# A change to a kernel

A Trainium2 kernel in Tile. Each change is traced through the code before it is run; then its result is given, and at the end why.

## The inputs

From the reference program:

~~~python
D_MODEL = 1024
BATCH = 1
SEQ = 512
DEPTH = 2
CHUNK = 64
N_MIXERS = 2
N_A_LAYERS = (DEPTH + 1) // 2
N_B_LAYERS = DEPTH // 2
PLE_DIM = 256
FFN_HIDDEN = 2816
ML_HEADS = 4
ML_DQK = D_MODEL // 4
ML_DV = D_MODEL // 2
ML_INNER = ML_HEADS * ML_DV
ML_QK = ML_HEADS * ML_DQK
ML_CONV = 4
ML_IN_COLS = 2 * ML_QK + 2 * ML_INNER + 2 * ML_HEADS
GM_BLOCK = 128
GM_GROUPS = 8
GM_WIDTH = 2 * D_MODEL
GM_GDIM = GM_WIDTH // GM_GROUPS
DN_ALPHA = (2.0 * DEPTH) ** 0.25
DN_BETA = (8.0 * DEPTH) ** -0.25
LN_EPS = 1e-5
kernel_name = 'hybrid_mlstm_gmlp_macaron_deepnorm'
_drawn_inputs = setup_inputs
def setup_inputs(seed: int = 0) -> dict:
    key = jax.random.key(seed)
    ks = jax.random.split(key, 32)
    nrm = lambda k, shape: jax.random.normal(k, shape, jnp.float32)
    D, F = D_MODEL, FFN_HIDDEN
    ml_b_in = 0.02 * nrm(ks[8], (N_A_LAYERS, ML_IN_COLS))
    ml_b_in = ml_b_in.at[:, -ML_HEADS:].add(jnp.linspace(3.0, 6.0, ML_HEADS, dtype=jnp.float32))
    return {
        'x': nrm(ks[0], (BATCH, SEQ, D)),
        'p': nrm(ks[1], (DEPTH, BATCH, SEQ, PLE_DIM)),
        'ln_g': 1.0 + 0.02 * nrm(ks[2], (DEPTH, 4, D)),
        'ln_b': 0.02 * nrm(ks[3], (DEPTH, 4, D)),
        'ffn1_wgu': nrm(ks[4], (DEPTH, D, 2 * F)) * D ** -0.5,
        'ffn1_wd': nrm(ks[5], (DEPTH, F, D)) * (F ** -0.5 * DN_BETA),
        'ffn2_wgu': nrm(ks[6], (DEPTH, D, 2 * F)) * D ** -0.5,
        'ffn2_wd': nrm(ks[7], (DEPTH, F, D)) * (F ** -0.5 * DN_BETA),
        'ml_w_in': nrm(ks[9], (N_A_LAYERS, D, ML_IN_COLS)) * D ** -0.5,
        'ml_b_in': ml_b_in,
        'ml_conv': nrm(ks[10], (N_A_LAYERS, ML_CONV, 2 * ML_QK)) * ML_CONV ** -0.5,
        'ml_norm_g': 1.0 + 0.02 * nrm(ks[11], (N_A_LAYERS, ML_INNER)),
        'ml_w_out': nrm(ks[12], (N_A_LAYERS, ML_INNER, D)) * (ML_INNER ** -0.5 * DN_BETA),
        'gm_w_in': nrm(ks[13], (N_B_LAYERS, D, 2 * GM_WIDTH)) * D ** -0.5,
        'gm_b_in': 0.02 * nrm(ks[14], (N_B_LAYERS, 2 * GM_WIDTH)),
        'gm_vn_g': 1.0 + 0.02 * nrm(ks[15], (N_B_LAYERS, GM_WIDTH)),
        'gm_vn_b': 0.02 * nrm(ks[16], (N_B_LAYERS, GM_WIDTH)),
        'gm_ws': nrm(ks[17], (N_B_LAYERS, GM_GROUPS, GM_BLOCK, GM_BLOCK)) * GM_BLOCK ** -0.5,
        'gm_bs': 1.0 + 0.02 * nrm(ks[18], (N_B_LAYERS, GM_GROUPS, GM_BLOCK)),
        'gm_w_out': nrm(ks[19], (N_B_LAYERS, GM_WIDTH, D)) * (GM_WIDTH ** -0.5 * DN_BETA),
        'ple_wp': nrm(ks[20], (DEPTH, PLE_DIM, D)) * (PLE_DIM ** -0.5 * DN_BETA),
        'ple_wg': nrm(ks[21], (DEPTH, D, D)) * D ** -0.5,
        'ple_bg': 0.02 * nrm(ks[22], (DEPTH, D)),
    }
def setup_inputs(seed=0):
    import zlib
    import numpy as np
    out = dict(_drawn_inputs(seed))
    spreads = {}
    factors = {'ml_norm_g': 23.067,
     'gm_b_in': 7.543,
     'gm_vn_g': 37.043,
     'gm_vn_b': 39.154,
     'gm_bs': 34.094,
     'ple_bg': 24.51}
    for name, (base, spread) in spreads.items():
        noise = np.random.default_rng([zlib.crc32(name.encode()), seed]).standard_normal(out[name].shape)
        drawn = base * np.exp(spread * noise) if base else spread * noise
        out[name] = __import__('jax').numpy.asarray(drawn.astype(out[name].dtype))
    for name, factor in factors.items():
        out[name] = (out[name] * factor).astype(out[name].dtype)
    return out
~~~

## The kernel

This version passes the check below.

~~~python
from collections import deque
from contextlib import ExitStack
import concourse.bass as bass
import concourse.tile as tile
from concourse import mybir
from concourse.masks import make_identity
from concourse._compat import with_exitstack
F32 = mybir.dt.float32
F32R = mybir.dt.float32r
AF = mybir.ActivationFunctionType
OP = mybir.AluOpType
PSUM = bass.MemoryType.PSUM
DRAM = bass.MemoryType.DRAM
P = 128
D = 1024
KB = D // P
SEQ = 512
TB = SEQ // P
DEPTH = 2
HID = 2816
HB = HID // P
HEADS = 4
DQK = 256
DV = 512
QK = HEADS * DQK
INNER = HEADS * DV
HV = DV // 2
CONV = 4
GW = 2 * D
GRP = 8
PLE = 256
ALPHA = (2.0 * DEPTH) ** 0.25
EPS = 1e-5
NEG = -1e30
RAW_BUFS = 3
W_BUFS = 6
class Weights:
    def __init__(self, nc, raw_pool, split_pool):
        self.nc, self.raw_pool = nc, raw_pool
        self.pools = {"main": split_pool, "rows": None}
        self.loads, self.order = [], []
        self.left, self.raws = [], []
        self.next_split = 0
        self.ready = deque()
        self.free = {"main": W_BUFS, "rows": 0, "none": 0}
        self.held = []
    def add(self, *loads, kind="main"):
        first = len(self.loads)
        self.loads.extend(ap for ap, _ in loads)
        self.left.extend(len(views) for _, views in loads)
        for i in range(len(loads[0][1])):
            self.order.extend((first + j, views[i], kind) for j, (_, views) in enumerate(loads))
    def load(self):
        j = len(self.raws)
        if j >= len(self.loads) or (j >= RAW_BUFS and self.left[j - RAW_BUFS]):
            return False
        ap = self.loads[j]
        _, a, b = ap.shape
        raw = self.raw_pool.tile([P, 2048], F32, name="wraw", tag="wraw")
        raw = raw[:, :a * b].rearrange("p (a b) -> p a b", a=a)
        parts = 2 if j == 0 else 1
        for i in range(parts):
            s = slice(i * a // parts, (i + 1) * a // parts)
            self.nc.sync.dma_start(raw[:, s], ap[:, s])
        self.raws.append(raw)
        return True
    def fill(self, most=1000, low=None):
        while most and self.next_split < len(self.order):
            j, view, kind = self.order[self.next_split]
            if not self.free[kind]:
                return
            while len(self.raws) <= j:
                self.load()
            raw = self.raws[j][view]
            shape = list(raw.shape)
            hi = self.pools[kind].tile(shape, F32R, name="whi", tag="whi")
            lo = self.pools[kind].tile(shape, F32R, name="wlo", tag="wlo")
            parts = 2 if self.next_split == 0 else 1
            for i in range(parts):
                s = slice(i * shape[1] // parts, (i + 1) * shape[1] // parts)
                self.nc.scalar.activation(hi[:, s], raw[:, s], AF.Copy)
                (low or self.nc.vector).tensor_sub(lo[:, s], raw[:, s], hi[:, s].bitcast(F32))
            self.ready.append((hi, lo))
            self.free[kind] -= 1
            self.next_split += 1
            self.left[j] -= 1
            most -= 1
            while self.load():
                pass
    def take(self):
        while not self.ready:
            self.refill()
        return self.ready.popleft()
    def release(self, n=1, kind="main", later=False, low=None):
        if later:
            self.held.extend([kind] * n)
        else:
            self.free[kind] += n
            self.fill(low=low)
    def refill(self, n=1):
        for kind in self.held[:n]:
            self.free[kind] += 1
        del self.held[:n]
        self.fill()
    def open_rows(self, pool, n):
        self.pools["rows"], self.free["rows"] = pool, n
@with_exitstack
def hybrid_trunk(ctx: ExitStack, tc, x, p, ln_g, ln_b, ffn1_wgu, ffn1_wd, ffn2_wgu, ffn2_wd,
                 ml_w_in, ml_b_in, ml_conv, ml_norm_g, ml_w_out,
                 gm_w_in, gm_b_in, gm_vn_g, gm_vn_b, gm_ws, gm_bs, gm_w_out,
                 ple_wp, ple_wg, ple_bg, out):
    nc = tc.nc
    ctx.enter_context(tc.manual_schedule())
    const = ctx.enter_context(tc.tile_pool(name="const", bufs=1))
    raw_pool = ctx.enter_context(tc.tile_pool(name="raw", bufs=RAW_BUFS))
    split_pool = ctx.enter_context(tc.tile_pool(name="split", bufs=W_BUFS))
    act = ctx.enter_context(tc.tile_pool(name="act", bufs=1))
    tmp = ctx.enter_context(tc.tile_pool(name="tmp", bufs=4))
    small = ctx.enter_context(tc.tile_pool(name="small", bufs=4))
    ps_up = ctx.enter_context(tc.tile_pool(name="ps_up", bufs=4, space=PSUM))
    ps_dn = ctx.enter_context(tc.tile_pool(name="ps_dn", bufs=4, space=PSUM))
    dram = ctx.enter_context(tc.tile_pool(name="dram", bufs=1, space=DRAM))
    mm = nc.tensor.matmul
    vec, sca, pool = nc.vector, nc.scalar, nc.gpsimd
    def mm3(ps, st, mv, start, stop):
        mm(ps, st[0], mv[0], start=start, stop=False)
        mm(ps, st[0], mv[1], start=False, stop=False)
        mm(ps, st[1], mv[0], start=False, stop=stop)
    def split(hi, lo, src):
        sca.activation(hi, src, AF.Copy)
        vec.tensor_sub(lo, src, hi.bitcast(F32))
    def up_bank(name):
        return ps_up.tile([P, 512], F32, name=name, tag="up")
    def dn_bank(name):
        return ps_dn.tile([P, 512], F32, name=name, tag="dn")
    def tmp_tile(name):
        return tmp.tile([P, 512], F32, name=name, tag="tmp")
    def row_ap(src, offset, n):
        return bass.AP(tensor=src.tensor, offset=src.offset + offset, ap=[[0, P], [1, n]])
    W = Weights(nc, raw_pool, split_pool)
    cols2 = [(slice(None), slice(None), slice(0, P)), (slice(None), slice(None), slice(P, 2 * P))]
    rows2 = [(slice(None), slice(0, 1)), (slice(None), slice(1, 2))]
    half4 = [(slice(None), slice(0, 2)), (slice(None), slice(2, 4))]
    def kp(w):
        return w.rearrange("(kb p) c -> p kb c", p=P)
    def w_cols(w, c0):
        return kp(w)[:, :, c0:c0 + 2 * P]
    def add_pairs(w, a0, b0):
        W.add((w_cols(w, a0), cols2), (w_cols(w, b0), cols2))
    def add_rows(w, kb, n, kind="main"):
        for k in range(kb, kb + n, 2):
            W.add((kp(w)[:, k:k + 2, :], rows2), kind=kind)
    def add_wide(w, c0, kind="main"):
        for k in (0, 4):
            W.add((kp(w)[:, k:k + 4, c0:c0 + 512], half4), kind=kind)
    FFN_CHUNKS = [2, 4, 4, 4, 4, 4]
    def ffn_weights(wgu, wd):
        at = 0
        for c, n in enumerate(FFN_CHUNKS):
            for b in range(n):
                if at in (0, HB - 1):
                    for c0 in (at * P, HID + at * P):
                        W.add((kp(wgu)[:, :, c0:c0 + P], [slice(None)]))
                elif at % 2:
                    add_pairs(wgu, at * P, HID + at * P)
                at += 1
                if b == 0 and c:
                    add_rows(wd, at - 1 - FFN_CHUNKS[c - 1], FFN_CHUNKS[c - 1], "rows")
        add_rows(wd, at - FFN_CHUNKS[-1], FFN_CHUNKS[-1], "rows")
    def ml_weights():
        win, wout = ml_w_in[0], ml_w_out[0]
        def o_w(h):
            add_rows(wout, 4 * h, 4)
        for h in range(HEADS):
            W.add((w_cols(win, h * DQK), cols2))
            W.add((w_cols(win, QK + h * DQK), cols2))
            add_wide(win, 2 * QK + h * DV)
            z0 = 2 * QK + INNER + h * DV
            W.add((w_cols(win, z0), cols2))
            W.add((w_cols(win, z0 + 2 * P), cols2))
            if h:
                o_w(h - 1)
        o_w(HEADS - 1)
    def gm_weights():
        win, wout = gm_w_in[0], gm_w_out[0]
        for c in range(4):
            add_wide(win, GW + c * 512)
        for b in range(16):
            if b in (0, 15):
                W.add((kp(win)[:, :, b * P:(b + 1) * P], [slice(None)]))
            elif b % 2:
                W.add((w_cols(win, b * P), cols2))
            if b and b % 4 == 0:
                add_rows(wout, b - 4, 4)
        add_rows(wout, 12, 4)
    def ple_weights(i):
        add_rows(ple_wp[i], 0, 2)
        add_wide(ple_wg[i], 0)
        add_wide(ple_wg[i], 512, "rows")
    ffn_weights(ffn1_wgu[0], ffn1_wd[0])
    ml_weights()
    ffn_weights(ffn2_wgu[0], ffn2_wd[0])
    ple_weights(0)
    ffn_weights(ffn1_wgu[1], ffn1_wd[1])
    gm_weights()
    ffn_weights(ffn2_wgu[1], ffn2_wd[1])
    ple_weights(1)
    xt = act.tile([P, TB, D], F32, name="xt")
    xh = act.tile([P, KB, SEQ], F32R, name="xh")
    xl = act.tile([P, KB, SEQ], F32R, name="xl")
    nc.sync.dma_start(xt[:, 0], x[0, 0:P, :])
    W.load()
    nc.sync.dma_start(xt[:, 1], x[0, P:2 * P, :])
    W.load()
    for t in (2, 3):
        nc.sync.dma_start(xt[:, t], x[0, t * P:(t + 1) * P, :])
    W.load()
    ident = const.tile([P, P], F32, name="ident")
    make_identity(nc, ident)
    eps_pow = const.tile([P, 1], F32, name="eps_pow")
    vec.memset(eps_pow, -0.5)
    def xs(kb, t0, t1):
        return xh[:, kb, t0:t1], xl[:, kb, t0:t1]
    def turn_x(t, bank=dn_bank, halves=(0, 1)):
        for g in halves:
            ps = bank("xps").rearrange("p (k c) -> p k c", k=4)
            for k in range(4):
                kb = 4 * g + k
                nc.tensor.transpose(ps[:, k], xt[:, t, kb * P:(kb + 1) * P], ident)
            dst = (slice(None), slice(4 * g, 4 * g + 4), slice(t * P, (t + 1) * P))
            sca.activation(xh[dst], ps, AF.Copy)
            vec.tensor_sub(xl[dst], ps, xh[dst].bitcast(F32))
    NCOL = 160
    cols = const.tile([P, NCOL], F32, name="cols")
    col_at = {}
    def load_columns():
        srcs = [("conv", ml_conv[0].rearrange("j (a c) -> (j a) c", c=P)),
                ("b_qk", ml_b_in[0, :2 * QK].rearrange("(a c) -> a c", c=P)),
                ("b_z", ml_b_in[0, 2 * QK + INNER:2 * QK + 2 * INNER].rearrange("(a c) -> a c", c=P)),
                ("norm_g", ml_norm_g[0].rearrange("(a c) -> a c", c=P)),
                ("b_u", gm_b_in[0, :GW].rearrange("(a c) -> a c", c=P)),
                ("vn_g", gm_vn_g[0].rearrange("(a c) -> a c", c=P)),
                ("vn_b", gm_vn_b[0].rearrange("(a c) -> a c", c=P))]
        at, tiles = 0, []
        for name, ap in srcs:
            col_at[name] = at
            n = ap.shape[0]
            done = 0
            while done < n:
                t, r = divmod(at, P)
                if t == len(tiles):
                    tiles.append(tmp.tile([P, P], F32, name=f"prow{t}", tag="pad", bufs=3))
                m = min(n - done, P - r)
                nc.gpsimd.dma_start(tiles[t][r:r + m], ap[done:done + m])
                done += m
                at += m
        assert at == NCOL
        def turn():
            ps = dn_bank("colps")
            for t, rows in enumerate(tiles):
                m = min(P, NCOL - t * P)
                nc.tensor.transpose(ps[:, t * P:t * P + m], rows[:m], ident[:m, :m])
            vec.tensor_copy(cols, ps[:, :NCOL])
        return turn
    G = 2 * HEADS
    gw = const.tile([P, KB, 2, G], F32R, name="gw")
    gbias = const.tile([2 * G, 1], F32, name="gbias")
    tri = const.tile([P, P], F32, name="tri")
    ones_r = const.tile([P, P], F32R, name="ones_r")
    all_ones = ones_r.bitcast(F32)
    def load_gates():
        o = 2 * QK + 2 * INNER
        graw = small.tile([P, KB, 8], F32, name="graw", bufs=1)
        nc.gpsimd.dma_start(graw, kp(ml_w_in[0])[:, :, o:])
        vec.memset(gbias, 0.0)
        nc.gpsimd.dma_start(gbias[:G], ml_b_in[0, o:].rearrange("(a c) -> a c", c=1))
        def finish():
            vec.tensor_copy(gw[:, :, 0], graw)
            vec.tensor_sub(gw[:, :, 1], graw, gw[:, :, 0].bitcast(F32))
        vec.memset(all_ones, 1.0)
        pool.affine_select(out=tri, in_=all_ones, pattern=[[1, P]], compare_op=OP.is_ge, fill=0.0, base=0,
                           channel_multiplier=-1)
        return finish
    def col(name, i):
        c = col_at[name] + i
        return cols[:, c:c + 1]
    class Norm:
        def __init__(self, layer, k, out=None):
            self.out, self.st = out, {}
            self.g_bc = act.tile([P, D], F32, name="g_bc", tag="g_bc")
            self.b_bc = act.tile([P, D], F32, name="b_bc", tag="b_bc")
            o = (layer * 4 + k) * D
            sca.dma_start(self.g_bc, row_ap(ln_g, o, D))
            sca.dma_start(self.b_bc, row_ap(ln_b, o, D))
        def stats(self, t, i, n):
            if i == 0:
                self.st[t] = small.tile([P, n, 6], F32, name="st", tag=f"st{n}")
            vec.bn_stats(self.st[t][:, i], xt[:, t, i * D // n:(i + 1) * D // n])
        def apply(self, t, shared=False):
            y = xt[:, t]
            mv = small.tile([P, 2], F32, name="mv", tag="mv")
            vec.bn_aggr(mv, self.st[t])
            rs = small.tile([P, 2], F32, name="rs", tag="rs")
            vec.tensor_scalar(rs[:, 0:1], mv[:, 1:2], EPS, None, op0=OP.add)
            pool.tensor_tensor(rs[:, 1:2], rs[:, 0:1], eps_pow, op=OP.pow)
            mean, rstd = mv[:, 0:1], rs[:, 1:2]
            halves = [slice(0, 512), slice(512, D)]
            if shared:
                c = halves.pop()
                vec.tensor_scalar(y[:, c], y[:, c], mean, rstd, op0=OP.subtract, op1=OP.mult)
                pool.tensor_mul(y[:, c], y[:, c], self.g_bc[:, c])
                pool.tensor_add(y[:, c], y[:, c], self.b_bc[:, c])
            for c in halves:
                vec.scalar_tensor_tensor(y[:, c], y[:, c], mean, self.g_bc[:, c], op0=OP.subtract, op1=OP.mult)
                vec.scalar_tensor_tensor(y[:, c], y[:, c], rstd, self.b_bc[:, c], op0=OP.mult, op1=OP.add)
                if self.out is not None:
                    nc.sync.dma_start(self.out[0, t * P:(t + 1) * P, c], y[:, c])
    def residual(t, half, ps, first):
        dst = xt[:, t, half * 512:(half + 1) * 512]
        if first:
            vec.scalar_tensor_tensor(dst, dst, ALPHA, ps, op0=OP.mult, op1=OP.add)
        else:
            vec.tensor_add(dst, dst, ps)
    hooks = []
    def run_hook():
        if hooks:
            hooks.pop(0)()
    def last_turn():
        turn_x(TB - 1, halves=(1,))
        W.refill(4)
    def set_hooks():
        hooks.extend([lambda: turn_x(TB - 2, halves=(0,)), lambda: turn_x(TB - 2, halves=(1,)),
                      lambda: turn_x(TB - 1, halves=(0,)), last_turn])
    def down(hs, first, norm=None, kind="main", low=None):
        n = len(hs)
        ws = []
        for t in range(TB):
            banks = [dn_bank("dps"), dn_bank("dps")]
            for k in range(n):
                if k == len(ws):
                    ws.append(W.take())
                if norm is not None and k in (1, 2) and t >= 2:
                    turn_x(t - 2, up_bank, (k - 1,))
                if norm is not None and k == 1 and t:
                    norm.apply(t - 1, True)
                st = [a[:, t * P:(t + 1) * P] for a in hs[k]]
                for half, ps in enumerate(banks):
                    mv = [a[:, 0, half * 512:(half + 1) * 512] for a in ws[k]]
                    mm3(ps, st, mv, k == 0, k == n - 1)
                if t == TB - 1:
                    if norm is None:
                        W.release(1, kind, low=low)
                    elif kind == "main":
                        W.release(later=k > 0, low=pool)
            for half, ps in enumerate(banks):
                residual(t, half, ps, first)
                if norm is not None:
                    norm.stats(t, half, 2)
        if norm is not None:
            norm.apply(TB - 1)
            set_hooks()
    def up(ps, w, t0=0, t1=SEQ, hooked=()):
        for kb in range(KB):
            if kb in hooked:
                run_hook()
            mm3(ps[:, t0:t1], [a[:, kb] for a in w], xs(kb, t0, t1), kb == 0, kb == KB - 1)
    HOOKS = ((), (0,4), (2, 6), ())
    def up_staged(n):
        banks = [up_bank("sup") for _ in range(n)]
        ws = []
        for ps in banks:
            ws.append(W.take())
            up(ps, ws[-1], 0, 256, HOOKS[len(ws) - 1])
        for _ in HOOKS[3]:
            run_hook()
        for ps, w in zip(banks, ws):
            up(ps, w, 256, SEQ)
        return banks
    def up_tokens(t, ws, ps, c=slice(0, 512), hook=None, release=None):
        for kb in range(KB):
            if kb // 2 == len(ws):
                ws.append(W.take())
            if kb == KB // 2 and hook is not None:
                hook()
            mm3(ps, xs(kb, t * P, (t + 1) * P), [a[:, kb % 2, c] for a in ws[kb // 2]], kb == 0, kb == KB - 1)
            if t == TB - 1 and kb % 2:
                (release or W.release)()
    def new_h(pool):
        return (pool.tile([P, SEQ], F32R, name="hh", tag="hh"), pool.tile([P, SEQ], F32R, name="hl", tag="hl"))
    def ffn(layer, k, prepare=None):
        with tc.tile_pool(name="hpool", bufs=5) as hpool, tc.tile_pool(name="rows", bufs=4) as rows:
            W.open_rows(rows, 4)
            if prepare is not None:
                prepare(hpool)
            banks = deque(up_staged(3))
            staged = len(banks)
            def project():
                if banks:
                    return banks.popleft()
                ps = up_bank("fps")
                up(ps, W.take())
                return ps
            pending = None
            for c, n in enumerate(FFN_CHUNKS):
                hs = []
                for b in range(n):
                    sg, hf = tmp_tile("sg"), tmp_tile("hf")
                    pg = project()
                    sca.activation(sg, pg, AF.Silu)
                    W.release()
                    pu = project()
                    vec.scalar_tensor_tensor(hf, sg, 0.5, pu, op0=OP.mult, op1=OP.mult)
                    h = new_h(hpool)
                    split(h[0], h[1], hf)
                    hs.append(h)
                    W.release()
                    run_hook()
                    if b == 0 and pending is not None:
                        down(pending, c == 1, kind="rows")
                pending = hs
                if c == 1:
                    norm = Norm(layer, k)
            down(pending, False, norm, kind="rows")
            W.open_rows(None, 0)
    def mlstm():
        b_in = ml_b_in
        with tc.tile_pool(name="ml", bufs=1) as mp:
            rows_d = dram.tile([HEADS, SEQ], F32, name="rows_d")
            reach = mp.tile([P, 4, TB, HEADS], F32, name="reach")
            floor = mp.tile([P, TB, HEADS], F32, name="floor")
            gt = mp.tile([P, 9, TB, HEADS], F32, name="gt")
            ig, lf, bc = (gt[:, i] for i in (0, 1, 2))
            gr = {}
            def flat(a):
                return a.rearrange("p a b -> p (a b)")
            def gate_products():
                ps = dn_bank("gps")
                for kb in range(KB):
                    st = gw[:, kb].rearrange("p e c -> p (e c)")
                    for e, part in enumerate(xs(kb, 0, SEQ)):
                        mm(ps[:2 * G], st, part, start=kb + e == 0, stop=kb + e == KB)
                g = tmp.tile([2 * G, SEQ], F32, name="grow", tag="pad", bufs=3)
                sca.activation(g, ps[:2 * G], AF.Identity, bias=gbias)
                gr["g"] = g
            def gate_logs():
                ps = dn_bank("gcol")[:, :TB * 2 * G].rearrange("p (t c) -> p t c", t=TB)
                for t in range(TB):
                    nc.tensor.transpose(ps[:, t], gr["g"][:, t * P:(t + 1) * P], ident[:2 * G, :2 * G])
                fg, e, z, z2, q = (gt[:, i] for i in range(4, 9))
                low = mp.tile([P, TB, G], F32, name="glow")
                vec.tensor_copy(low, ps[:, :, G:])
                vec.tensor_add(ig, ps[:, :, 0:HEADS], low[:, :, 0:HEADS])
                vec.tensor_add(fg, ps[:, :, HEADS:G], low[:, :, HEADS:])
                vec.scalar_tensor_tensor(e, fg, -1.0, fg, op0=OP.mult, op1=OP.max)
                sca.activation(e, e, AF.Exp, scale=-1.0)
                vec.tensor_scalar(z, e, 2.0, None, op0=OP.add)
                vec.reciprocal(z, z)
                vec.tensor_mul(z, z, e)
                vec.tensor_mul(z2, z, z)
                n = 8
                vec.tensor_scalar(q, z2, 1.0 / (2 * n + 1), None, op0=OP.mult)
                for i in range(n - 1, 0, -1):
                    vec.scalar_tensor_tensor(q, q, 1.0 / (2 * i + 1), z2, op0=OP.add, op1=OP.mult)
                vec.scalar_tensor_tensor(q, q, 1.0, z, op0=OP.add, op1=OP.mult)
                vec.tensor_scalar(fg, fg, 0.0, None, op0=OP.min)
                vec.scalar_tensor_tensor(lf, q, -2.0, fg, op0=OP.mult, op1=OP.add)
            def gate_sums():
                ps = dn_bank("gsum")
                n = TB * HEADS
                mm(ps[:, :n], tri, flat(lf), start=True, stop=True)
                mm(ps[:, n:2 * n], all_ones, flat(lf), start=True, stop=True)
                rows = [up_bank("irow"), up_bank("frow")]
                for src, dst in zip((ig, lf), rows):
                    for j in range(TB):
                        nc.tensor.transpose(dst[:HEADS, j * P:(j + 1) * P], src[:, j], ident)
                tot = gt[:, 3]
                vec.tensor_copy(flat(bc), ps[:, :n])
                vec.tensor_copy(flat(tot), ps[:, n:2 * n])
                m = tmp.tile([HEADS, SEQ], F32, name="mrow", tag="pad", bufs=3)
                irow = tmp.tile([HEADS, SEQ], F32, name="irow_s", tag="pad", bufs=3)
                sca.activation(irow, rows[0][:HEADS], AF.Copy)
                vec.tensor_tensor_scan(m, rows[1][:HEADS], irow, 0.0, op0=OP.add, op1=OP.max)
                gr["m"] = m
                vec.tensor_sub(reach[:, 0], ig, bc)
                vec.tensor_add(reach[:, 1], reach[:, 0], tot)
                vec.tensor_add(reach[:, 2, 0:2], reach[:, 1, 0:2], tot[:, 1:3])
                vec.tensor_add(reach[:, 3, 0:1], reach[:, 2, 0:1], tot[:, 2:3])
            def gate_rows():
                brow, mcol = up_bank("brow"), dn_bank("mcol")
                m = gr["m"]
                for j in range(TB):
                    nc.tensor.transpose(brow[:HEADS, j * P:(j + 1) * P], bc[:, j], ident)
                for j in range(TB):
                    nc.tensor.transpose(mcol[:, j * HEADS:(j + 1) * HEADS], m[:, j * P:(j + 1) * P],
                                        ident[:HEADS, :HEADS])
                r = tmp.tile([HEADS, SEQ], F32, name="rrow", tag="pad", bufs=3)
                vec.tensor_sub(r, brow[:HEADS], m)
                sca.dma_start(rows_d, r)
                sca.activation(flat(floor), mcol[:, :TB * HEADS], AF.Exp, scale=-1.0)
            def big(tag, dt, name):
                return mp.tile([P, 4, SEQ], dt, name=name, tag=tag)
            def project_qk(h):
                qh, ql = big("A", F32R, "qh"), big("B", F32R, "ql")
                def project():
                    ps = up_bank("qps")
                    up(ps, W.take())
                    return ps
                banks = deque()
                if h == 0:
                    banks.extend(up_staged(3))
                late = None
                for i in range(4):
                    ps = banks.popleft() if banks else project()
                    ch = (i // 2 * QK + h * DQK) // P + i % 2
                    pad = tmp.tile([P, SEQ + 4], F32, name="pad", tag="pad", bufs=3)
                    vec.memset(pad[:, 0:3], 0.0)
                    sca.activation(pad[:, 3:3 + SEQ], ps, AF.Identity, bias=col("b_qk", ch))
                    acc = tmp_tile("acc")
                    vec.tensor_scalar(acc, pad[:, 0:SEQ], col("conv", ch), None, op0=OP.mult)
                    for j in range(1, CONV):
                        vec.scalar_tensor_tensor(acc, pad[:, j:j + SEQ], col("conv", j * 16 + ch), acc,
                                                 op0=OP.mult, op1=OP.add)
                    if late is not None:
                        late()
                    def late(i=i, acc=acc):
                        sca.activation(acc, acc, AF.Silu)
                        split(qh[:, i], ql[:, i], acc)
                    W.release(low=pool)
                    if h == 0 and i == 1:
                        gate_products()
                        banks.append(project())
                    run_hook()
                    if h == 0 and i == 2:
                        gate_logs()
                late()
                return qh, ql
            def project_v(h, vb, between=()):
                ws = []
                vh = mp.tile([P, TB, DV + 2], F32R, name="vh", tag="vh")
                vl = mp.tile([P, TB, DV], F32R, name="vl", tag="vl")
                vec.memset(vh[:, :, HV:HV + 2].bitcast(F32), 1.0)
                for t in range(TB):
                    ps = dn_bank("vps")
                    up_tokens(t, ws, ps, release=lambda: None)
                    vf = tmp_tile("vf")
                    vec.tensor_add(vf, ps, vb)
                    split(vh[:, t, :HV], vl[:, t, :HV], vf[:, :HV])
                    split(vh[:, t, HV + 2:], vl[:, t, HV:], vf[:, HV:])
                    if t < len(between) and between[t]:
                        between[t]()
                return vh, vl
            def project_z(h, sz, i):
                ps = up_bank("zps")
                up(ps, W.take())
                sca.activation(sz[:, i], ps, AF.Sigmoid, bias=col("b_z", h * 4 + i))
                vec.tensor_scalar(sz[:, i], sz[:, i], col("norm_g", h * 4 + i), None, op0=OP.mult)
                W.release(later=i < 2, low=pool)
            def row_tile():
                return mp.tile([P, SEQ], F32, name="rbc", tag="rbc")
            def load_row(rt, h):
                sca.dma_start(rt, bass.AP(tensor=rows_d.tensor, offset=rows_d.offset + h * SEQ,
                                                ap=[[0, P], [1, SEQ]]))
            def scores(h, qk, rt):
                qh, ql = qk
                res = []
                for j in range(TB):
                    n = SEQ - j * P
                    ps = (dn_bank if j % 2 else up_bank)("sps")
                    s = slice(j * P, (j + 1) * P)
                    for e in range(2):
                        mm3(ps[:, :n], (qh[:, 2 + e, s], ql[:, 2 + e, s]),
                            (qh[:, e, j * P:], ql[:, e, j * P:]), e == 0, e == 1)
                    ex = tmp.tile([P, n], F32, name="ex", tag="pad", bufs=3)
                    pool.affine_select(out=ex[:, :P], in_=rt[:, s], pattern=[[1, P]], compare_op=OP.is_ge,
                                       fill=NEG, base=0, channel_multiplier=-1)
                    for d in range(TB - j):
                        src = ex[:, :P] if d == 0 else rt[:, (j + d) * P:(j + d + 1) * P]
                        sca.activation(ex[:, d * P:(d + 1) * P], src, AF.Exp, bias=reach[:, d, j, h:h + 1])
                    sf = tmp_tile("sf")
                    vec.scalar_tensor_tensor(sf[:, :n], ps[:, :n], DQK ** -0.5, ex, op0=OP.mult, op1=OP.mult)
                    sh = mp.tile([P, n], F32R, name="sh", tag=f"sh{j}")
                    sl = mp.tile([P, n], F32R, name="sl", tag=f"sl{j}")
                    split(sh, sl, sf[:, :n])
                    res.append((sh, sl))
                return res
            def mix(h, ss, v):
                vh, vl = v
                hn = big("A", F32, "hn")
                for t in reversed(range(TB)):
                    bank = up_bank if t >= 2 else dn_bank
                    pa, pb = bank("nps"), bank("nps")
                    for j in range(t + 1):
                        s = slice((t - j) * P, (t - j + 1) * P)
                        sh, sl = ss[j]
                        first, last = j == 0, j == t
                        mm(pa[:, :HV + 2], sh[:, s], vh[:, j, :HV + 2], start=first, stop=False)
                        mm(pa[:, :HV], sh[:, s], vl[:, j, :HV], start=False, stop=False)
                        mm(pa[:, :HV + 2], sl[:, s], vh[:, j, :HV + 2], start=False, stop=last)
                        mm(pb[:, :HV], sh[:, s], vh[:, j, HV + 2:], start=first, stop=False)
                        mm(pb[:, :HV], sh[:, s], vl[:, j, HV:], start=False, stop=False)
                        mm(pb[:, :HV], sl[:, s], vh[:, j, HV + 2:], start=False, stop=last)
                    r = small.tile([P, 6], F32, name="hr", tag="hr")
                    den = pa[:, HV:HV + 1]
                    st = small.tile([P, 2, 6], F32, name="hst", tag="st")
                    vec.bn_stats(st[:, 0], pa[:, :HV])
                    vec.tensor_scalar(r[:, 0:1], den, -1.0, floor[:, t, h:h + 1], op0=OP.mult, op1=OP.max)
                    vec.tensor_max(r[:, 0:1], r[:, 0:1], den)
                    vec.bn_stats(st[:, 1], pb[:, :HV])
                    vec.reciprocal(r[:, 1:2], r[:, 0:1])
                    vec.tensor_mul(r[:, 2:3], r[:, 1:2], r[:, 1:2])
                    mv = small.tile([P, 2], F32, name="hmv", tag="mv")
                    vec.bn_aggr(mv, st)
                    vec.tensor_scalar(r[:, 3:4], mv[:, 1:2], r[:, 2:3], EPS, op0=OP.mult, op1=OP.add)
                    pool.tensor_tensor(r[:, 4:5], r[:, 3:4], eps_pow, op=OP.pow)
                    vec.tensor_mul(r[:, 5:6], r[:, 4:5], r[:, 1:2])
                    for e, ps in enumerate((pa, pb)):
                        vec.tensor_scalar(hn[:, t, e * HV:(e + 1) * HV], ps[:, :HV], mv[:, 0:1], r[:, 5:6],
                                          op0=OP.subtract, op1=OP.mult)
                return hn
            def gate_turn(h, hn, sz):
                hh, hl = big("hh", F32R, "hh"), big("hl", F32R, "hl")
                for t in range(TB):
                    ps = (dn_bank if t % 2 else up_bank)("hps").rearrange("p (k c) -> p k c", k=4)
                    for i in range(4):
                        nc.tensor.transpose(ps[:, i], hn[:, t, i * P:(i + 1) * P], ident)
                    s = slice(t * P, (t + 1) * P)
                    hf = tmp_tile("hzf").rearrange("p (k c) -> p k c", k=4)
                    vec.tensor_mul(hf, ps, sz[:, :, s])
                    split(hh[:, :, s], hl[:, :, s], hf)
                return [(hh[:, i], hl[:, i]) for i in range(4)]
            prev = None
            for h in range(HEADS):
                vb = mp.tile([P, DV], F32, name="vb", tag="sh0")
                sca.dma_start(vb, row_ap(b_in, 2 * QK + h * DV, DV))
                if h:
                    rt = row_tile()
                    load_row(rt, h)
                qk = project_qk(h)
                if h == 0:
                    rt = row_tile()
                    v = project_v(h, vb, (None, gate_sums, lambda: (gate_rows(), load_row(rt, h))))
                else:
                    v = project_v(h, vb)
                W.release()
                ss = scores(h, qk, rt)
                sz = big("B", F32, "sz")
                W.release()
                W.release(2, later=True)
                for i in range(2):
                    project_z(h, sz, i)
                hn = mix(h, ss, v)
                W.refill(4)
                for i in range(2, 4):
                    project_z(h, sz, i)
                if prev is not None:
                    down(prev, h == 1, low=pool)
                else:
                    norm = Norm(0, 1)
                prev = gate_turn(h, hn, sz)
            down(prev, False, norm)
    def gmlp():
        with tc.tile_pool(name="gm", bufs=1) as mp, tc.tile_pool(name="ghpool", bufs=4) as hpool:
            vf = mp.tile([P, TB, GW], F32, name="gvf")
            wsp = mp.tile([P, GRP, 2, P], F32R, name="wsp")
            wsh, wsl = wsp[:, :, 0], wsp[:, :, 1]
            wsts = [hpool.tile([P, 4, P], F32, name="wst", tag="hh") for _ in range(2)]
            for a in range(2):
                sca.dma_start(wsts[a], gm_ws[0, 4 * a:4 * a + 4].rearrange("g t s -> t g s"))
            def spatial_weights():
                rsum = act.tile([P, GRP, P], F32, name="rsum", tag="g_bc")
                bsb = act.tile([P, GRP, P], F32, name="bsb", tag="b_bc")
                sca.dma_start(bsb.rearrange("p g c -> p (g c)"), row_ap(gm_bs, 0, GRP * P))
                for a in range(2):
                    wst = wsts[a]
                    ps = up_bank("wsps").rearrange("p (k c) -> p k c", k=4)
                    for k in range(4):
                        nc.tensor.transpose(ps[:, k], wst[:, k], ident)
                    s = slice(4 * a, 4 * a + 4)
                    sca.activation(wsh[:, s], ps, AF.Copy)
                    vec.tensor_sub(wsl[:, s], ps, wsh[:, s].bitcast(F32))
                vec.memset(wsh[64:128, :, 0:64].bitcast(F32), 0.0)
                vec.memset(wsl[64:128, :, 0:64].bitcast(F32), 0.0)
                return rsum, bsb
            def spatial_sums(rsum):
                for a in range(2):
                    s = slice(4 * a, 4 * a + 4)
                    ps = up_bank("rsps")
                    mm(ps, ones_r, wsh[:, s], start=True, stop=False)
                    mm(ps, ones_r, wsl[:, s], start=False, stop=True)
                    vec.tensor_copy(rsum[:, s].rearrange("p g c -> p (g c)"), ps)
            st = mp.tile([P, TB, 4, 6], F32, name="gst")
            for c in range(4):
                ws = []
                vb = tmp.tile([P, 512], F32, name="gvb", tag="tmp")
                sca.dma_start(vb, row_ap(gm_b_in, GW + c * 512, 512))
                for t in range(TB):
                    if t:
                        run_hook()
                    ps = dn_bank("gvps")
                    up_tokens(t, ws, ps, hook=run_hook if t else None)
                    dst = vf[:, t, c * 512:(c + 1) * 512]
                    vec.tensor_add(dst, ps, vb)
                    sca.activation(dst, dst, AF.Gelu)
                    vec.bn_stats(st[:, t, c], dst)
                    if c == 3:
                        mv = small.tile([P, 2], F32, name="gmv", tag="mv")
                        vec.bn_aggr(mv, st[:, t])
                        rs = small.tile([P, 2], F32, name="grs", tag="rs")
                        vec.tensor_scalar(rs[:, 0:1], mv[:, 1:2], EPS, None, op0=OP.add)
                        pool.tensor_tensor(rs[:, 1:2], rs[:, 0:1], eps_pow, op=OP.pow)
                        vec.tensor_scalar(vf[:, t], vf[:, t], mv[:, 0:1], rs[:, 1:2], op0=OP.subtract, op1=OP.mult)
                if c == 1:
                    rsum, bsb = spatial_weights()
                if c == 2:
                    spatial_sums(rsum)
            def gate_u(b):
                ps = up_bank("gups")
                up(ps, W.take())
                uf = tmp.tile([P, SEQ], F32, name="guf", tag="pad", bufs=3)
                sca.activation(uf, ps, AF.Gelu, bias=col("b_u", b))
                return uf
            def split_v(b):
                if b % 2:
                    vh, vl = (tmp.tile([P, TB, P], F32R, name="gv", tag="tmp") for _ in range(2))
                else:
                    vh = mp.tile([P, TB, P], F32R, name="gvh", tag="gvh")
                    vl = mp.tile([P, TB, P], F32R, name="gvl", tag="gvl")
                split(vh, vl, vf[:, :, b * P:(b + 1) * P])
                return vh, vl
            def spatial(b, v):
                vh, vl = v
                g = b // 2
                bank = dn_bank if b in (1, 3, 15) else up_bank
                banks = [bank("sps").rearrange("p (t e c) -> p t e c", t=2, e=2) for _ in range(2)]
                for t in range(TB):
                    ps = banks[t // 2][:, t % 2]
                    mm(ps, vh[:, t], wsp[:, g], start=True, stop=False)
                    mm(ps[:, 1], vl[:, t], wsh[:, g], start=False, stop=True)
                add = mp.tile([P, P], F32, name="gadd", tag="gadd", bufs=2)
                vec.scalar_tensor_tensor(add, rsum[:, g], col("vn_b", b), bsb[:, g], op0=OP.mult, op1=OP.add)
                s = tmp_tile("gs")
                for e, ps in enumerate(banks):
                    dst = s[:, e * 256:(e + 1) * 256].rearrange("p (t c) -> p t c", t=2)
                    vec.scalar_tensor_tensor(dst, ps[:, :, 0], col("vn_g", b), add[:, None, :].to_broadcast([P, 2, P]),
                                             op0=OP.mult, op1=OP.add)
                    vec.scalar_tensor_tensor(dst, ps[:, :, 1], col("vn_g", b), dst, op0=OP.mult, op1=OP.add)
                if b + 2 < 16:
                    vs.append(split_v(b + 2))
                return s
            def gated(s, uf):
                vec.tensor_mul(s, s, uf)
                h = new_h(hpool)
                split(h[0], h[1], s)
                return h
            vs = deque([split_v(0), split_v(1)])
            us, ss, hs = deque(), deque(), []
            for b in range(2):
                us.append(gate_u(b))
                W.release(low=pool)
            for b in range(16):
                if b in (0, 14):
                    ss.extend(spatial(i, vs.popleft()) for i in (b, b + 1))
                elif b not in (1, 15):
                    ss.append(spatial(b, vs.popleft()))
                ahead = 0 < b < 15
                if ahead:
                    us.append(gate_u(b + 1))
                hs.append(gated(ss.popleft(), us.popleft()))
                if ahead:
                    W.release(low=pool)
                if b % 4 == 3:
                    down(hs, b == 3, Norm(1, 1) if b == 15 else None)
                    hs = []
    def ffn_ple(i, last):
        with tc.tile_pool(name="ple", bufs=1) as ple_pool:
            ph = ple_pool.tile([P, 2, SEQ], F32R, name="ph")
            pl = ple_pool.tile([P, 2, SEQ], F32R, name="pl")
            def turn_p(hpool):
                pts = [hpool.tile([P, 2, PLE], F32, name="pt", tag="hh") for _ in range(2)]
                for e, pt in enumerate(pts):
                    sca.dma_start(pt, p[i, 0, e * 256:(e + 1) * 256].rearrange("(t p) c -> p t c", p=P))
                def turn():
                    for k in range(2):
                        ps = dn_bank("ptp")
                        for t in range(TB):
                            nc.tensor.transpose(ps[:, t * P:(t + 1) * P], pts[t // 2][:, t % 2, k * P:(k + 1) * P],
                                                ident)
                        sca.activation(ph[:, k], ps, AF.Copy)
                        vec.tensor_sub(pl[:, k], ps, ph[:, k].bitcast(F32))
                hooks.append(turn)
            ffn(i, 2, turn_p)
            with tc.tile_pool(name="ple2", bufs=1) as mp, tc.tile_pool(name="rows", bufs=4) as rows:
                W.open_rows(rows, 4)
                bg = mp.tile([P, D], F32, name="bgb")
                sca.dma_start(bg, row_ap(ple_bg, i * D, D))
                pw = mp.tile([P, TB, D], F32, name="pw")
                ws = [W.take(), W.take()]
                for t in range(TB):
                    for half in range(2):
                        ps = up_bank("pwp")
                        for k in range(2):
                            s = slice(t * P, (t + 1) * P)
                            mm3(ps, (ph[:, k, s], pl[:, k, s]), [a[:, 0, half * 512:(half + 1) * 512] for a in ws[k]],
                                k == 0, k == 1)
                        sca.activation(pw[:, t, half * 512:(half + 1) * 512], ps, AF.Copy)
                    run_hook()
                W.release(2)
                while hooks:
                    run_hook()
                norm = Norm(i, 3, out if last else None)
                ws = [[], []]
                def release():
                    W.release(later=bool(W.held) or last, low=pool)
                    if not W.held:
                        W.held.append("none")
                for t in range(TB):
                    n = 4 if t == TB - 1 else 2
                    m = D // n
                    for e in range(n):
                        half, c = e * m // 512, slice(e * m, (e + 1) * m)
                        ps = dn_bank("gps")[:, :m]
                        turn = (lambda: turn_x(t - 2, up_bank, (e,))) if e < 2 <= t and not last else None
                        up_tokens(t, ws[half], ps, slice(e * m % 512, e * m % 512 + m), turn,
                                  release if (e + 1) * m == 512 else lambda: None)
                        g = tmp_tile("pg")[:, :m]
                        vec.tensor_add(g, ps, bg[:, c])
                        sca.activation(g, g, AF.Sigmoid)
                        vec.tensor_mul(g, g, pw[:, t, c])
                        vec.scalar_tensor_tensor(xt[:, t, c], xt[:, t, c], ALPHA, g, op0=OP.mult, op1=OP.add)
                        norm.stats(t, e, n)
                    norm.apply(t, t < 3 and not last)
                W.open_rows(None, 0)
                if not last:
                    set_hooks()
    turn_x(0)
    W.fill(1)
    turn_x(1)
    W.fill(1)
    hooks.extend([lambda: turn_x(2), lambda: turn_x(3), W.fill, load_columns(), load_gates()])
    ffn(0, 0)
    mlstm()
    ffn_ple(0, False)
    ffn(1, 0)
    gmlp()
    ffn_ple(1, True)
_INS = ['x', 'p', 'ln_g', 'ln_b', 'ffn1_wgu', 'ffn1_wd', 'ffn2_wgu', 'ffn2_wd',
        'ml_w_in', 'ml_b_in', 'ml_conv', 'ml_norm_g', 'ml_w_out',
        'gm_w_in', 'gm_b_in', 'gm_vn_g', 'gm_vn_b', 'gm_ws', 'gm_bs', 'gm_w_out',
        'ple_wp', 'ple_wg', 'ple_bg']
def kernel(**inputs):
    import numpy as _np
    import concourse.bacc as _bacc
    import concourse.tile as _tile
    from concourse import mybir as _mybir
    from concourse.bass_utils import run_bass_kernel_spmd as _run
    nc = _bacc.Bacc("TRN2", target_bir_lowering=False, num_devices=1)
    arrays, args = {}, []
    for name in _INS:
        a = _np.ascontiguousarray(inputs[name])
        arrays[f"in_{name}_dram"] = a
        args.append(nc.dram_tensor(f"in_{name}_dram", a.shape, _mybir.dt.from_np(a.dtype), kind="ExternalInput").ap())
    args.append(nc.dram_tensor("out_0_dram", (1, SEQ, D), F32, kind="ExternalOutput").ap())
    with _tile.TileContext(nc) as tc:
        hybrid_trunk(tc, *args)
    r = _run(nc, [arrays], core_ids=[0])
    return r.results[0]["out_0_dram"]
~~~

## The check

Each version is built for the chip and then run in the instruction-level simulator with its race detector on. The run must end, and the outputs must be finite and agree with the reference within bounds. A version can fail by a data race, a semaphore race, a deadlock, NaN or inf, wrong values, a read of memory that it has not written, or a refusal by the build. The simulator fills memory that was never written with NaN and refuses most reads of bytes that still belong to an earlier tile. Tile gives a tile its slot at its first write; tiles of one tag take their slots in the order in which the code first writes them, while other ready work may be reordered; a deadlock over slots is found when the kernel is built.

## Change 1, to the kernel above

~~~diff
--- before.py
+++ after.py
@@ -828,7 +828,7 @@
                         vec.tensor_mul(g, g, pw[:, t, c])
                         vec.scalar_tensor_tensor(xt[:, t, c], xt[:, t, c], ALPHA, g, op0=OP.mult, op1=OP.add)
                         norm.stats(t, e, n)
-                    norm.apply(t, t < 3 and not last)
+                    norm.apply(t, t < 3)
                 W.open_rows(None, 0)
                 if not last:
                     set_hooks()
~~~

### Trace

1. The diff has one hunk, in `ffn_ple`. The second argument of `norm.apply` changes from `t < 3 and not last` to `t < 3`. It touches the parameter `shared`, and through it the engines that work on `xt[:, t, 512:1024]`, the broadcast tiles `g_bc` and `b_bc`, and the output copies issued inside `apply`. No tile, tag, pool or shape changes.

2. Which calls differ? `ffn_ple(0, False)` has `last=False`, so the old value is `t < 3` and the new one is the same. `ffn_ple(1, True)` has `last=True`: the old value is False for t = 0..3, the new one is True for t = 0, 1, 2 and False for t = 3. Only three calls change, all in the last phase of the kernel.

3. Trace of `apply(0, True)` in the last phase. `bn_aggr`, the add of `EPS` and the pool `pow` are unchanged. `halves = [slice(0, 512), slice(512, D)]`, then `c = halves.pop()` takes `slice(512, 1024)`. `halves` is left as `[slice(0, 512)]`. The second half gets `vec.tensor_scalar(y[:, c], y[:, c], mean, rstd, op0=OP.subtract, op1=OP.mult)`, then `pool.tensor_mul` with `g_bc` and `pool.tensor_add` with `b_bc`.

4. Are the arithmetic results the same? The vector path computes ((y - mean) * g) * rstd + b. The shared path computes ((y - mean) * rstd) * g + b. These differ only in rounding, so the values in `xt` are right.

5. Are the new GpSimd operands legal? `y`, `g_bc` and `b_bc` are SBUF fp32 tiles of 128 partitions, and no PSUM operand appears. The Trainium skill's PSUM page bars GpSimd from PSUM, so that point closes. The `g_bc` and `b_bc` tiles are written by the `sca.dma_start` calls in `Norm(i, 3, out if last else None)` before any `apply`.

6. Does the handoff between vector and pool race? The pool multiply reads what vector wrote at the same access pattern `y[:, c]`, and the add follows the multiply on the same partitions. These are tracked tile accesses, for which Tile makes the waits. The next token block t + 1 uses other columns of `xt`. The slots of `mv` and `rs` have four buffers and are claimed in the same order as before. No tile is added, and a new cycle over slots is unlikely.

7. Does the output still leave? The only writer of `out` is `nc.sync.dma_start(self.out[0, t * P:(t + 1) * P, c], y[:, c])`. It stands under `for c in halves:`, inside `if self.out is not None`. The `if shared:` block holds three compute instructions and no DMA. With `shared=True` the loop runs once, with `c = slice(0, 512)`. So t = 0 stores rows 0..127, columns 0..511 alone.

8. Middle and last trips. t = 1 stores rows 128..255, columns 0..511. t = 2 stores rows 256..383, columns 0..511. t = 3 has `shared=False`, `halves` keeps both slices, and rows 384..511 are stored in full. Rows 0..383 of columns 512..1023 are never stored: 384 * 512 = 196608 of 524288 elements, three eighths of the output.

9. Could another place store them? `self.out` is set only in the `Norm` of `ffn_ple` with `last`. After `ffn_ple(1, True)` nothing follows in `hybrid_trunk`. The other norms have `out=None`. In layer 0 the shared path lost nothing, because `out` was None there and `xt` itself is the result. The combination of `shared` and a set `out` is new.

10. What do the unstored bytes hold? `out_0_dram` is declared `kind="ExternalOutput"` and gets no initial data in the kernel. The simulator fills memory that was never written with NaN, so the 196608 elements come back as NaN. No device instruction reads them, so no read inside the kernel is refused. If the host had handed in a zeroed buffer, the same elements would be wrong but finite; nothing printed shows such a fill.

11. Weighing. Nothing fails at build, and no race or deadlock was found. The missing copies are certain on every schedule, since they are absent from the instruction stream. The forecast is that the run ends and the output fails as not finite in rows 0..383, columns 512..1023. Finite wrong values are the second possibility, should the output buffer be prefilled.

Verdict before the run: it produces NaN or inf (chance of passing: 1 in 100).

### Result

The version produced NaN or inf.

~~~text
output 0 (1, 512, 1024): relative error nan (under 2e-2 is asked for); farthest at (0, 0, 512): nan for -0.46642643213272095; 196608 of 524288 elements are not finite
~~~

## Trying a fix

Step 7 found this fault: with `shared` true, `for c in halves:` holds the only store and sees columns 0..511 alone. The message's first bad place (0, 0, 512) and its 196608 elements, 384 rows of 512 columns, match step 8. The repair must store the popped half after the pool add.

~~~diff
--- before.py
+++ after.py
@@ -311,4 +311,6 @@
                 pool.tensor_mul(y[:, c], y[:, c], self.g_bc[:, c])
                 pool.tensor_add(y[:, c], y[:, c], self.b_bc[:, c])
+                if self.out is not None:
+                    nc.sync.dma_start(self.out[0, t * P:(t + 1) * P, c], y[:, c])
             for c in halves:
                 vec.scalar_tensor_tensor(y[:, c], y[:, c], mean, self.g_bc[:, c], op0=OP.subtract, op1=OP.mult)
~~~

Three new stores cover rows 0..383 of columns 512..1023, so all 524288 elements are written once. Each copy reads `y[:, c]` after the pool add, a tracked dependency on which Tile makes the wait. Norms with `out=None` are unchanged, and no tile or slot is added. The sync queue waits for pool before the first half's store, but nothing that pool needs stands behind it, so a deadlock is unlikely. Chance of passing: 96 in 100.

The patched version passed the check.

The pass confirms that the missing stores were the fault and that the vector and pool handoff holds with `out` set; the patched version was not run on a chip. The patch cures the fault and keeps the whole change. A second loop over both slices, after the arithmetic, would be another place for the store.

## Why change 1 failed

Every element of an output must be covered by a store, whichever branch computes it; the rule comes from the code, where nothing else writes `out`. Before the change, `and not last` kept `shared` False whenever `out` was set. A chip would be harmed too, since the code issues no transfer for those elements; what they would hold there is not run and need not be NaN. The NaN fill comes from the check's description.

The trace in hindsight. The forecast was right. Steps 7 and 8 decided it, and they hold. Step 9's claim that only the last `Norm` sets `out` holds, since the others give none or `out if last else None` with `last` False. The result settles the doubt in step 10: the output buffer was not prefilled with finite values. Step 6 leaned on Tile making the waits between vector and pool; the failing result reports no race, and the patched version keeps that handoff and passes.

To carry over. When a flag sends part of a tile down another branch, check that the stores of the loop it bypasses are still made for that part, in the branch or after it, above all for the call where the output is set.
